# A change to a kernel

A Trainium2 kernel in raw Bass. Each change is traced through the code before it is run; then its result is given, and at the end why.

## The inputs

From the reference program:

~~~python
D_MODEL = 1024
BATCH = 1
SEQ = 512
DEPTH = 2
CHUNK = 64
N_MIXERS = 2
EPS = 1e-6
A_HEADS = 16
A_KV_HEADS = 4
A_GROUP = A_HEADS // A_KV_HEADS
A_HEAD_DIM = 64
A_WINDOW = 128
A_WIN_CHUNKS = A_WINDOW // CHUNK
A_BAND = A_WIN_CHUNKS * CHUNK
A_QKV_DIM = (A_HEADS + 2 * A_KV_HEADS) * A_HEAD_DIM
REL_BUCKETS = 32
REL_MAX_DIST = 128
B_HEADS = 4
B_KEY_DIM = D_MODEL // 2
B_VAL_DIM = D_MODEL
B_HK = B_KEY_DIM // B_HEADS
B_HV = B_VAL_DIM // B_HEADS
B_GATE_RANK = 16
B_GATE_NORM = 16.0
B_IN_DIM = 2 * B_KEY_DIM + 2 * B_VAL_DIM + B_GATE_RANK
D_FF = 2816
CONV_W = 3
N_A_LAYERS = (DEPTH + 1) // 2
N_B_LAYERS = DEPTH // 2
NEG = -1e30
kernel_name = "hybrid_swa_sink_gla_convffn"
_drawn_inputs = setup_inputs
def setup_inputs(seed: int = 0) -> dict:
    key = jax.random.key(seed)
    ks = jax.random.split(key, 20)
    f32 = jnp.float32
    nrm = lambda k, shape, scale: jax.random.normal(k, shape, f32) * scale
    return {
        "x": nrm(ks[0], (BATCH, SEQ, D_MODEL), 1.0),
        "mix_norm": 1.0 + nrm(ks[1], (DEPTH, D_MODEL), 0.05),
        "ffn_norm": 1.0 + nrm(ks[2], (DEPTH, D_MODEL), 0.05),
        "final_norm": 1.0 + nrm(ks[3], (D_MODEL,), 0.05),
        "rel_bias": nrm(ks[4], (REL_BUCKETS, A_HEADS), 0.5),
        "a_w_qkv": nrm(ks[5], (N_A_LAYERS, D_MODEL, A_QKV_DIM), D_MODEL ** -0.5),
        "a_sinks": nrm(ks[6], (N_A_LAYERS, A_HEADS), 0.5),
        "a_w_o": nrm(ks[7], (N_A_LAYERS, A_HEADS * A_HEAD_DIM, D_MODEL), (A_HEADS * A_HEAD_DIM) ** -0.5),
        "b_w_in": nrm(ks[8], (N_B_LAYERS, D_MODEL, B_IN_DIM), D_MODEL ** -0.5),
        "b_w_gate": nrm(ks[9], (N_B_LAYERS, B_GATE_RANK, B_KEY_DIM), B_GATE_RANK ** -0.5),
        "b_gate_bias": nrm(ks[10], (N_B_LAYERS, B_KEY_DIM), 0.1),
        "b_norm": 1.0 + nrm(ks[11], (N_B_LAYERS, B_HV), 0.05),
        "b_w_o": nrm(ks[12], (N_B_LAYERS, B_VAL_DIM, D_MODEL), B_VAL_DIM ** -0.5),
        "f_w_up": nrm(ks[13], (DEPTH, D_MODEL, 2 * D_FF), D_MODEL ** -0.5),
        "f_conv_w": nrm(ks[14], (DEPTH, CONV_W, D_FF), CONV_W ** -0.5),
        "f_conv_b": nrm(ks[15], (DEPTH, D_FF), 0.02),
        "f_w_down": nrm(ks[16], (DEPTH, D_FF, D_MODEL), D_FF ** -0.5),
    }
def setup_inputs(seed=0):
    import zlib
    import numpy as np
    out = dict(_drawn_inputs(seed))
    spreads = {}
    factors = {'a_sinks': 8.0, 'f_conv_b': 3.413}
    for name, (base, spread) in spreads.items():
        noise = np.random.default_rng([zlib.crc32(name.encode()), seed]).standard_normal(out[name].shape)
        drawn = base * np.exp(spread * noise) if base else spread * noise
        out[name] = __import__('jax').numpy.asarray(drawn.astype(out[name].dtype))
    for name, factor in factors.items():
        out[name] = (out[name] * factor).astype(out[name].dtype)
    return out
~~~

## The kernel

This version passes the check below. Parts that the changes do not touch are left out, as marked.

~~~python
from contextlib import ExitStack
import numpy as np
import concourse.bass as bass
from concourse import mybir
F32, F32R, U32 = mybir.dt.float32, mybir.dt.float32r, mybir.dt.uint32
ALU, ACT, AX = mybir.AluOpType, mybir.ActivationFunctionType, mybir.AxisListType
P = 128
T = 512
D = 1024
KT_D = D // P
FF = 2816
FT = FF // P
HALF = FT // 2
# ... lines 14 to 25 left out
SLOTS = 4
TH = T // 2
DVE_TILES = 6
A_K, A_V, A_Q, A_O = 0, 2, 4, 12
UP0, DOWN0 = 20, 64
B_V, B_Q, B_K, B_G, B_O = 80, 88, 92, 96, 104
UP1, DOWN1 = 112, 156
UP, DOWN = (UP0, UP1), (DOWN0, DOWN1)
# ... lines 34 to 36 left out
def trunk(nc, xT, gains, w_qkv, sinks, rel_bias, w_o, w_bin, w_ga, w_gate, b_norm, w_bo, w_up, conv_w, conv_b,
          w_down, onehot, ident, causal, causal_pair, out, bias_rows):
    with ExitStack() as ctx:
# ... lines 40 to 46 left out
        def sem(name):
            return ctx.enter_context(nc.semaphore(name))
        X = place("X", [P, KT_D, T])
        XH = place("XH", [P, KT_D, T], F32R)
        XL = place("XL", [P, KT_D, T], F32R)
        WH = place("WH", [P, SLOTS, HALF * P], F32R)
        slots_at = place_at[0]
        WRAW = place("WRAW", [P, SLOTS, HALF * P])
        WL = place("WL", [P, SLOTS, HALF * P], F32R, at=slots_at)
        R = place("R", [P, T])
# ... lines 57 to 65 left out
        CONVW = place("CONVW", [P, 2, FT, 3])
        CONVB = place("CONVB", [P, 2, FT])
# ... lines 68 to 84 left out
        AH = place("AH", [P, FT, T], F32R)
        AL = place("AL", [P, FT, T], F32R)
        GS = place("GS", [P, 2, T + 2])
        CV = place("CV", [P, 2, T])
# ... lines 89 to 127 left out
        fifth = {A_O + 4: (fifth_raw_a, fifth_hi_a, fifth_lo_a), B_O + 4: (fifth_raw_b, fifth_hi_b, fifth_lo_b)}
        ga_at = max(end_a, end_ffn, place_at[0])
        GA = place("GA", [P, KT_D, P], F32R, at=ga_at)
        AM = place("AM", [P, 2, 4, P], at=ga_at)
        KUT = place("KUT", [P, 4, P], at=ga_at + 4 * 2 * 4 * P)
        assert ga_at + 8 * KT_D * P <= nc.sbuf_usable_end
# ... lines 134 to 139 stand in the diff
        x_landed = [sem(f"x_landed{i}") for i in range(4)]
        gain_landed, rel_landed, consts = sem("gain_landed"), sem("rel_landed"), sem("consts")
        ones_set, eps_set = sem("ones_set"), sem("eps_set")
        small_set = sem("small_set")
        xh_ready, xl_ready = sem("xh_ready"), sem("xl_ready")
        sq_ready, ss_ready = sem("sq_ready"), sem("ss_ready")
        ms_done, std_ready, r_ready = sem("ms_done"), sem("std_ready"), sem("r_ready")
        tb_done, tb_ready, rows_out, bias_in = sem("tb_done"), sem("tb_ready"), sem("rows_out"), sem("bias_in")
        bias_ready, k_dup = sem("bias_ready"), sem("k_dup")
        vt_done, v_copied = sem("vt_done"), sem("v_copied")
        scores_done, s_ready, max_ready = sem("scores_done"), sem("s_ready"), sem("max_ready")
        exp_done, p_ready, pt_done, pt_ready = sem("exp_done"), sem("p_ready"), sem("pt_done"), sem("pt_ready")
        pv_done, oh_ready, ol_ready = sem("pv_done"), sem("oh_ready"), sem("ol_ready")
        dve_step = sem("dve_step")
        pool_step = sem("pool_step")
        c0_ready, c1_ready, conv_ready = sem("c0_ready"), sem("c1_ready"), sem("conv_ready")
        silu_ready, slr_ready, ah_ready, al_ready = sem("silu_ready"), sem("slr_ready"), sem("ah_ready"), sem("al_ready")
        gal_ready, ga_done, ga_ready = sem("gal_ready"), sem("ga_done"), sem("ga_ready")
        z_done, ln_ready, gk_ready, cum_done = sem("z_done"), sem("ln_ready"), sem("gk_ready"), sem("cum_done")
        act_step = sem("act_step")
        c_copied, d_ready, e_ready, epr_ready = sem("c_copied"), sem("d_ready"), sem("e_ready"), sem("epr_ready")
        vtt_done, vv_ready = sem("vtt_done"), sem("vv_ready")
        kd_ready, ku_ready, am_zero = sem("kd_ready"), sem("ku_ready"), sem("am_zero")
        carried = sem("carried")
        a_done, am_ready, kut_done, kut_ready = sem("a_done"), sem("am_ready"), sem("kut_done"), sem("kut_ready")
        u_done, st_ready, o_done, o_ready = sem("u_done"), sem("st_ready"), sem("o_done"), sem("o_ready")
        hsum_ready, hms_done, hstd_ready = sem("hsum_ready"), sem("hms_done"), sem("hstd_ready")
        sg_ready, y_ready, yh_ready, yl_ready = sem("sg_ready"), sem("y_ready"), sem("yh_ready"), sem("yl_ready")
        last_done, last_sq_ready = sem("last_done"), sem("last_sq_ready")
        diag_ready, r_spread = sem("diag_ready"), sem("r_spread")
        gained, pool_fin = sem("gained"), sem("pool_fin")
        fin_ready, out_written = sem("fin_ready"), sem("out_written")
# ... lines 172 to 177 stand in the diff
                s = u % SLOTS if isinstance(u, int) else first
                if not isinstance(u, int) or u >= SLOTS:
                    sp.wait_ge(unit_done, u - SLOTS + 1)
                sp.dma_start(WRAW[:, s, 0:k * P], src).then_inc(raw_landed[s], 16)
            def load_fifth(u, src):
                sp.wait_ge(hi_ready, u - SLOTS + 1)
                sp.dma_start(fifth[u][0][:], src).then_inc(raw_landed[0], 16)
            def load_all(u0, src, n, k):
                with sp.Fori(0, n - SLOTS + 1, SLOTS) as i:
                    for s in range(SLOTS):
                        sp.wait_ge(unit_done, i + (u0 + s - SLOTS + 1))
                        sp.dma_start(WRAW[:, s, 0:k * P], src[bass.ds(i + s, 1)].rearrange("a p c -> p (a c)"))\
                          .then_inc(raw_landed[s], 16)
            sp.dma_start(WRAW[:, 0, 0:D // 2], w_qkv[0, :, 0:D // 2]).then_inc(first_landed, 16)
            sp.dma_start(X[:, 0:2], xT[:, 0:2]).then_inc(x_landed[0], 16)
            sp.dma_start(WRAW[:, 0, D // 2:D], w_qkv[0, :, D // 2:D]).then_inc(raw_landed[0], 16)
# ... lines 194 to 196 left out
            for u in range(1, A_O):
                load(u, w_qkv[u], KT_D)
            for u in range(A_O, A_O + 4):
                load(u, w_o[u - A_O], KT_D)
            load_fifth(A_O + 4, w_o[4])
# ... lines 202 to 208 stand in the diff
            sp.wait_ge(vtt_done, 8)
            sp.wait_ge(kd_ready, 4)
            sp.wait_ge(ku_ready, 4)
            load_fifth(B_O + 4, w_bo[4])
# ... lines 213 to 219 stand in the diff
                for m0, m1 in pieces:
                    sp.wait_ge(fin_ready, DVE_TILES * half + m1)
                    sp.dma_start(out[:, m0:m1, tokens], X[:, m0:m1, tokens]).then_inc(out_written, 16)
                sp.wait_ge(pool_fin, (KT_D - DVE_TILES) * (half + 1))
                sp.dma_start(out[:, DVE_TILES:, tokens], X[:, DVE_TILES:, tokens]).then_inc(out_written, 16)
# ... lines 225 to 229 left out
        def _(pe):
            mm = nc.tensor.matmul
            def product(s, bank, hi, lo, kbs, wkb, start=True, stop=True, part_ready=None, wh=None, wl=None):
                wh, wl = wh or WH[:, s], wl or WL[:, s]
                last = None
                for n, kb in enumerate(kbs):
                    if part_ready is not None:
                        pe.wait_ge(part_ready[0], part_ready[1] + kb + 1)
                    c = (wkb + n) * P
                    for w, x in ((wh, hi), (wh, lo), (wl, hi)):
                        last = mm(PS[:, bank], w[:, c:c + P], x[:, kb],
# ... lines 241 to 248 stand in the diff
            def mean_square(st):
                pe.wait_ge(ss_ready, KT_D * (st + 1))
                mm(PS[:, B4], ONES[:], SS[:], start=True, stop=True).then_inc(ms_done, 1)
            def up_phase(layer, st):
                u0 = UP[layer]
                for j in range(4):
                    unit(u0 + j, j, XH, XL, part_ready=(xl_ready, KT_D * st))
                    if j == 0:
# ... lines 257 to 265 stand in the diff
                               start=half == 0, stop=half == 1)
            def down_phase(layer):
                u0 = DOWN[layer]
                for s in range(SLOTS):
# ... lines 270 to 276 stand in the diff
                            pe.wait_ge(al_ready, FT * layer + kb + 1)
                            for w, x in ((WH, AH), (WH, AL), (WL, AH)):
                                last = mm(PS[:, 0], w[:, 1, n * P:(n + 1) * P], x[:, kb], start=False,
# ... lines 280 to 289 stand in the diff
            product(0, 0, XH, XL, range(4, 8), 4, start=False, part_ready=(xl_ready, 0)).then_inc(unit_done, 1)
            pe.wait_ge(rel_landed, 32)
            mm(PS[0:A_HEADS, B5, 0:REL], RB[0:32, :], HOT[0:32, :], start=True, stop=True).then_inc(tb_done, 1)
            unit(1, 1, XH, XL)
            pe.wait_ge(lo_ready, 3)
            product(2, 2, XH, XL, range(0, 4), 0, stop=False)
            pe.wait_ge(ones_set, 1)
            mean_square(0)
            product(2, 2, XH, XL, range(4, 8), 4, start=False).then_inc(unit_done, 1)
            unit(3, 3, XH, XL)
            unit(4, 0, XH, XL)
# ... lines 301 to 304 left out
            for bank, half, first in V_TILES:
                for f in range(2):
                    c = half * 2 * P + f * P
                    last = nc.tensor.transpose(PS[:, bank, c:c + P], VT[:, f, first:first + P], IDENT[:])
            last.then_inc(vt_done, 1)
            unit(5, 1, XH, XL)
# ... lines 311 to 345 left out
            def out_part(u, kbs, hi, lo, start, stop):
                return product(u % 4, u % 4, hi, lo, kbs, kbs[0], start=start, stop=stop)
            for k in range(16):
                g, p = divmod(k, 4)
# ... lines 350 to 363 stand in the diff
                scores(k)
                if k >= 2:
                    turn_probs(k - 2)
                if k >= 3:
# ... lines 368 to 379 left out
            for u in range(A_O, A_O + 4):
                out_part(u, range(6, 8), OH, OL, False, True).then_inc(unit_done, 1)
            unit(A_O + 4, 0, OH, OL, wh=fifth[A_O + 4][1], wl=fifth[A_O + 4][2])
            for u in range(A_O + 5, A_O + 8):
                unit(u, u % 4, OH, OL)
# ... lines 385 to 387 left out
            for kb in range(KT_D):
                pe.wait_ge(xl_ready, 2 * KT_D + kb + 1)
                for x in (XH, XL):
                    last = mm(PS[:, B5], GA[:, kb], x[:, kb], start=kb == 0 and x is XH,
                              stop=kb == KT_D - 1 and x is XL)
# ... lines 393 to 409 left out
            def turn_values(j):
                pe.wait_ge(unit_evac, B_V + j + 1)
# ... lines 412 to 421 left out
            for j in range(16):
                unit(B_V + j, j % 4, XH, XL)
# ... lines 424 to 477 left out
            for h in range(BH):
                head_scores(h)
                u = B_G + 2 * h
                if h == 0:
                    pe.wait_ge(unit_evac, B_G)
                unit(u, u % 4, XH, XL, bank=0, banks=2)
# ... lines 484 to 497 stand in the diff
                    head_square(3)
                    pe.wait_ge(o_ready, 8)
                pe.wait_ge(yl_ready, 4)
                out_part(u, range(0, 4), YH, YL, True, False)
# ... lines 502 to 504 left out
            for u in range(B_O, B_O + 4):
                pe.wait_ge(yl_ready, 8)
                out_part(u, range(6, 8), YH, YL, False, True).then_inc(unit_done, 1)
            unit(B_O + 4, 0, YH, YL, wh=fifth[B_O + 4][1], wl=fifth[B_O + 4][2])
            for u in range(B_O + 5, B_O + 8):
                unit(u, u % 4, YH, YL)
# ... lines 511 to 517 stand in the diff
                    for w, x in ((WH, AH), (WH, AL), (WL, AH)):
                        last = mm(PS[:, END_BANKS[half][0], 0:TH], w[:, s, c:c + P], x[:, kb, half * TH:(half + 1) * TH],
                                  start=kb == 0 and w is WH and x is AH, stop=kb == FT - 1 and w is WL)
                return last
            def sums(half):
# ... lines 523 to 529 left out
                last.then_inc(ms_done, 1)
            def spread(half):
                for j in range(2):
                    t = 2 * half + j
                    pe.wait_ge(diag_ready, t + 1)
# ... lines 535 to 541 stand in the diff
            last_tile(1, range(5, 10))
            spread(0)
            last_tile(1, range(10, FT)).then_inc(last_done, 1)
            sums(1)
            spread(1)
# ... lines 547 to 561 stand in the diff
                A(XH[:, m:m + 1, :], X[:, m:m + 1, :], ACT.Copy, scale=GAIN[:, st, m:m + 1]).then_inc(xh_ready, 1)
            def x_square(st, m):
                if KT_D * st + m >= 2:
                    act.wait_ge(ss_ready, m + (KT_D * st - 1))
                A(SQ[:, m % 2], X[:, m], ACT.Square).then_inc(sq_ready, 1)
            def x_tile(st, m, m_even=None):
                par = m % 2 if m_even is None else m_even
                if not isinstance(m, int) or KT_D * st + m >= 2:
                    act.wait_ge(ss_ready, m + (KT_D * st - 1))
                tile = after_wait(m)
                if st < 4:
                    A(XH[:, tile, :], X[:, tile, :], ACT.Copy, scale=GAIN[:, st, tile]).then_inc(xh_ready, 1)
                A(SQ[:, par:par + 1, :], X[:, tile, :], ACT.Square).then_inc(sq_ready, 1)
            def std(st):
                act.wait_ge(ms_done, st + 1)
                A(STD[:], PS[:, B4], ACT.Sqrt, bias=EPSC[:], scale=1.0 / D).then_inc(std_ready, 1)
            def ffn_step(layer, m, par, before=None, after=None):
                u, f = UP[layer] + 2 * m, FT * layer + m
                act.wait_ge(unit_evac, u + 1)
                tile = after_wait(m)
                A(CV[:, par], GS[:, par, 2:T + 2], ACT.Identity, bias=CONVB[:, layer, tile],
                  scale=CONVW[:, layer, tile, 2]).then_inc(c0_ready, 1)
                if after:
                    after()
                act.wait_ge(conv_ready, f + 1)
                A(CV[:, par], CV[:, par], ACT.Silu).then_inc(silu_ready, 1)
                act.wait_ge(unit_evac, u + 2)
                tile = after_wait(m)
                nc.scalar.copy(AH[:, tile, :], AC[:, par:par + 1, :]).then_inc(ah_ready, 1)
            def ffn(layer, st):
                u0, d0 = UP[layer], DOWN[layer]
                for j in range(2):
                    act.wait_ge(unit_evac, u0 - 1 + j)
                    x_tile(st, 6 + j)
                    hi_unit(u0 + 2 + j)
# ... lines 597 to 603 stand in the diff
                            act.wait_ge(raw_landed[s + 1], landed)
                            nc.scalar.copy(WH[:, s + 1, 0:D], WRAW[:, s + 1, 0:D]).then_inc(hi_ready, 1)
                        ffn_step(layer, i + (j - 1), j, after=second)
                hi_unit(d0)
                ffn_step(layer, FT - 2, 0, after=lambda: hi_unit(d0 + 1))
                hi_unit(d0 + 2)
# ... lines 610 to 622 stand in the diff
                x_tile(st + 1, 6)
                if d0 + 16 < DOWN1:
                    hi_unit(d0 + 17)
                    hi_unit(d0 + 18)
                if st + 1 < 4:
                    act.wait_ge(unit_evac, d0 + 16)
# ... lines 629 to 633 left out
            nc.scalar.copy(WARM[:, 0:1], EPSC[:])
            act.wait_ge(first_landed, 16)
            nc.scalar.copy(WH[:, 0, 0:D // 2], WRAW[:, 0, 0:D // 2]).then_inc(first_hi, 1)
            act.wait_ge(gain_landed, 16)
            for m in range(KT_D):
# ... lines 639 to 641 left out
                if m == 1:
                    act.wait_ge(raw_landed[0], 16)
                    nc.scalar.copy(WH[:, 0, D // 2:D], WRAW[:, 0, D // 2:D]).then_inc(hi_ready, 1)
                if m in (3, 5):
                    x_square(0, (m - 3) // 2)
            hi_unit(1)
            for m in range(2, KT_D):
                x_square(0, m)
                if m == 3:
                    hi_unit(2)
                if m == 6:
                    hi_unit(3)
                if m == 5:
                    act.wait_ge(tb_done, 1)
                    nc.scalar.copy(TB[0:A_HEADS, :], PS[0:A_HEADS, B5, 0:REL]).then_inc(tb_ready, 1)
# ... lines 657 to 661 left out
            hi_unit(4)
            hi_unit(5)
# ... lines 664 to 683 left out
            hi_unit(6)
            act.wait_ge(vt_done, 1)
            for bank, tiles in ((B5, V[:, 0, 0:2]), (B6, V[:, 0, 2:4]), (B7, V[:, 1, 1:3]), (B4, V[:, 1, 3:4])):
                n = 2 if bank != B4 else 1
                nc.scalar.copy(tiles, PS[:, bank, 0:2 * P * n].rearrange("p (t f) -> p t f", t=n)).then_inc(v_copied, 1)
            hi_unit(7)
            def softmax_exp(k):
# ... lines 691 to 693 left out
                for i in range(4):
                    A(PB[:, k % 2, i], SB[:, k % 2, i], ACT.Exp, bias=NM[:, k % 2, i:i + 1],
                      accum_out=SUM[:, k % 2, i:i + 1])
                A(ES[:, k % 2], SM[:, k % 2], ACT.Exp).then_inc(exp_done, 1)
            def probs_copy(k):
# ... lines 699 to 701 left out
                nc.scalar.copy(PT[:, k % 2], PS[:, B6].rearrange("p (i c) -> p i c", i=4)).then_inc(pt_ready, 1)
# ... lines 703 to 707 left out
            def o_hi(k):
                act.wait_ge(pv_done, k + 1)
                nc.scalar.copy(o_tiles(OH, k), o_view(k)).then_inc(oh_ready, 1)
            for k in range(16):
# ... lines 712 to 717 left out
                if k % 2 == 0 and k <= 8:
                    hi_unit(8 + k // 2)
                elif 9 <= k <= 12 and k != 10:
                    hi_unit(k + 3 if k > 9 else 13)
                elif k == 14:
# ... lines 723 to 734 left out
            def decays(h):
                act.wait_ge(cum_done, h + 1)
                nc.scalar.copy(EU[:, h], PS[:, B6 + h % 2]).then_inc(c_copied, 1)
                A(EP[:, h], PS[:, B6 + h % 2], ACT.Exp, scale=1.0 / GATE_NORM)
                A(EN[:, h], PS[:, B6 + h % 2], ACT.Exp, scale=-1.0 / GATE_NORM).then_inc(e_ready, 1)
                act.wait_ge(d_ready, h + 1)
                A(EU[:, h], EU[:, h], ACT.Exp, scale=1.0 / GATE_NORM)
                A(DEC[:, h], CL[:, h], ACT.Exp, scale=1.0 / GATE_NORM).then_inc(ln_ready, 1)
# ... lines 743 to 746 left out
            def gates(t0):
                for t in (t0, t0 + 1):
                    act.wait_ge(z_done, t + 1)
                    A(GT[:, t, 0], PS[:, B6 + t % 2], ACT.Abs).then_inc(act_step, 1)
                for t in (t0, t0 + 1):
                    act.wait_ge(act_step, 3 * t0 + 2)
                    A(GT[:, t, 0], GT[:, t, 0], ACT.Exp, scale=-1.0).then_inc(act_step, 1)
                for t in (t0, t0 + 1):
                    act.wait_ge(act_step, 3 * t0 + 4)
                    A(GT[:, t, 1], GT[:, t, 0], ACT.Ln, bias=1.0).then_inc(act_step, 1)
# ... lines 757 to 765 left out
            def head_keys(h):
                act.wait_ge(kut_done, h + 1)
                nc.scalar.copy(KUT[:], PS[:, B5].rearrange("p (i c) -> p i c", i=4)).then_inc(kut_ready, 1)
            def head_outputs(h):
                for vt, o in ((0, EN), (1, EU)):
                    act.wait_ge(o_done, 2 * h + vt + 1)
                    nc.scalar.copy(o[:, h], PS[:, 2 + vt]).then_inc(act_step, 1)
                    if h >= 1 and vt == 0:
                        act.wait_ge(hms_done, h)
                    A(SQ[:, vt], PS[:, 2 + vt], ACT.Square).then_inc(o_ready, 1)
            def head_std(h):
# ... lines 777 to 779 left out
                A(STD[:], PS[:, B4], ACT.Sqrt, bias=EPSC[:], scale=1.0 / HV).then_inc(hstd_ready, 1)
            def silu(j):
                act.wait_ge(unit_evac, B_G + j + 1)
                A(SG[:, j], SG[:, j], ACT.Silu).then_inc(sg_ready, 1)
            def head_hi(h):
                for vt in range(2):
                    act.wait_ge(y_ready, 2 * h + vt + 1)
                    nc.scalar.copy(YH[:, 2 * h + vt], (EN if vt == 0 else EU)[:, h]).then_inc(yh_ready, 1)
            for h in range(BH):
                u = B_G + 2 * h
                hi_unit(u + 3)
# ... lines 791 to 796 left out
                hi_unit(u + 4)
# ... lines 798 to 800 left out
            hi_unit(B_O + 3)
            head_std(3)
            head_hi(3)
            hi_unit(B_O + 4)
            for m in range(6):
                act.wait_ge(unit_evac, B_O + m + 1)
                x_tile(3, m)
                if m >= 1:
                    hi_unit(B_O + 4 + m)
            ffn(1, 3)
            A(WARM[:, 1:2], EPSC[:], ACT.Sqrt)
            last = KT_D - 1
            for m in range(DVE_TILES, last):
                A(X[:, m], X[:, m], ACT.Copy, scale=GAIN[:, 4, m:m + 1]).then_inc(gained, 1)
            for half in range(2):
                tokens = slice(half * TH, (half + 1) * TH)
                act.wait_ge(last_sq_ready, half + 1)
                A(X[:, last, tokens], X[:, last, tokens], ACT.Copy, scale=GAIN[:, 4, last:last + 1]).then_inc(gained, 1)
                act.wait_ge(ms_done, 5 + half)
                A(RMS[:, 2 * half:2 * half + 2], PS[:, END_BANKS[half][1], 0:2], ACT.Sqrt, bias=EPSC[:],
                  scale=1.0 / D).then_inc(std_ready, 1)
        @block.vector
        def _(dve):
# ... lines 824 to 829 left out
            def lo(u, s, k):
                dve.wait_ge(hi_ready, u + 1)
                tt(WL[:, s, 0:k * P], WRAW[:, s, 0:k * P], WH[:, s, 0:k * P].bitcast(F32), ALU.subtract)\
                    .then_inc(lo_ready, 1)
            def lo_unit(u):
                if u in fifth:
                    raw, high, low = fifth[u]
                    dve.wait_ge(hi_ready, u + 1)
                    tt(low[:], raw[:], high[:].bitcast(F32), ALU.subtract).then_inc(lo_ready, 1)
                else:
                    lo(u, u % 4, ksize(u))
            def tile_of(m):
                return slice(m, m + 1) if isinstance(m, int) else bass.ds(m, 1)
            def x_lo(st, m):
                tile = tile_of(m)
                dve.wait_ge(xh_ready, m + (KT_D * st + 1))
                stt(XL[:, tile, :], X[:, tile, :], GAIN[:, st, tile], XH[:, tile, :].bitcast(F32),
                    ALU.mult, ALU.subtract).then_inc(xl_ready, 1)
            def x_add(u_last, m, bank, n=1):
                tile = tile_of(m)
                dve.wait_ge(unit_done, u_last + 1)
                tt(X[:, tile, :], PS[:, bank:bank + 1], X[:, tile, :], ALU.add).then_inc(unit_evac, n)
            def inverse_rms(st):
                dve.wait_ge(std_ready, st + 1)
                nc.vector.reciprocal(R[:], STD[:]).then_inc(r_ready, 1)
                dve.wait_ge(r_ready, st + 1)
            def ffn_step(layer, m, par, mid=None, after=None):
                u, f = UP[layer] + 2 * m, FT * layer + m
                tile = tile_of(m)
                gate, up = (0, 1) if par == 0 else (2, 3)
                dve.wait_ge(unit_done, u + 1)
                tt(GS[:, par, 2:T + 2], PS[:, gate], R[:], ALU.mult).then_inc(unit_evac, 1)
                if mid:
                    mid()
                dve.wait_ge(c0_ready, f + 1)
                stt(CV[:, par], GS[:, par, 1:T + 1], CONVW[:, layer, tile, 1], CV[:, par], ALU.mult, ALU.add)\
                    .then_inc(c1_ready, 1)
                dve.wait_ge(c1_ready, f + 1)
                stt(CV[:, par], GS[:, par, 0:T], CONVW[:, layer, tile, 0], CV[:, par], ALU.mult, ALU.add)\
                    .then_inc(conv_ready, 1)
                if after:
                    after()
                dve.wait_ge(unit_done, u + 2)
                dve.wait_ge(slr_ready, f + 1)
                tt(AC[:, par], PS[:, up], CV[:, par], ALU.mult).then_inc(unit_evac, 1)
                dve.wait_ge(ah_ready, f + 1)
                tt(AL[:, tile, :], AC[:, par:par + 1, :], AH[:, tile, :].bitcast(F32), ALU.subtract).then_inc(al_ready, 1)
            def ffn(layer, st):
                u0, d0 = UP[layer], DOWN[layer]
                for j in range(2):
                    x_add(u0 - 2 + j, 6 + j, 2 + j)
                    x_lo(st, 6 + j)
                    lo_unit(u0 + 2 + j)
                nc.vector.memset(GS[:, :, 0:2], 0.0)
                inverse_rms(st)
                with dve.Fori(1, FT - 1, 2) as i:
                    for j in range(2):
                        s = 2 * j
# ... lines 888 to 903 stand in the diff
                    x_add(d0 + 2 * m + 1, m, 2 * (m % 2), 2)
                    if st + 1 < 4:
                        x_lo(st + 1, m)
                        lo_unit(d0 + 17 + (m - 6))
            first = slice(0, D // 2)
            dve.wait_ge(first_hi, 1)
            tt(WL[:, 0, first], WRAW[:, 0, first], WH[:, 0, first].bitcast(F32), ALU.subtract).then_inc(first_lo, 1)
            dve.wait_ge(gain_landed, 16)
            for m in range(KT_D):
# ... lines 913 to 915 left out
                if m == 1:
                    rest = slice(D // 2, D)
                    dve.wait_ge(hi_ready, 1)
                    tt(WL[:, 0, rest], WRAW[:, 0, rest], WH[:, 0, rest].bitcast(F32), ALU.subtract).then_inc(lo_ready, 1)
            for u in range(1, 4):
                lo_unit(u)
            inverse_rms(0)
            for t in range(2):
                dve.wait_ge(unit_done, A_K + t + 1)
                for half in range(2):
                    rows = slice(64 * half, 64 * half + 64)
                    last = tt(KT[rows, 2 * t + half, half], PS[rows, t], R[rows], ALU.mult)
                last.then_inc(unit_evac, 1)
                if t:
                    lo_unit(4)
            for t in range(2):
                dve.wait_ge(unit_done, A_V + t + 1)
                tt(VT[:, t], PS[:, 2 + t], R[:], ALU.mult).then_inc(unit_evac, 1)
                lo_unit(5 + t)
            def queries(u):
                dve.wait_ge(unit_done, u + 1)
                by_chunk = lambda t: t.rearrange("p (c q) -> p c q", q=CHUNK)
                a = CHUNK * (u % 2)
                tt(QT[:, (u - A_Q) // 2 % 2, :, a:a + CHUNK], by_chunk(PS[:, u % 4]), by_chunk(R[:]), ALU.mult)\
# ... lines 940 to 942 left out
            lo_unit(7)
            queries(A_Q + 1)
            def softmax_max(k):
# ... lines 946 to 953 left out
                stt(items(SB[:, b].rearrange("p i c -> p (i c)")), items(PS[:, B4 + b]), A_SCALE, bias,
                    ALU.mult, ALU.add).then_inc(s_ready, 1)
# ... lines 956 to 961 left out
                ts(NM[:, b], MX[:, b], -1.0, None, ALU.mult).then_inc(max_ready, 1)
            def softmax_divide(k):
                b = k % 2
                dve.wait_ge(exp_done, k + 1)
                link(tt(RD[:, b], SUM[:, b], ES[:, b], ALU.add))
                link(nc.vector.reciprocal(RD[:, b], RD[:, b]))
                tt(PB[:, b], PB[:, b], RD[:, b].unsqueeze(2).to_broadcast([P, 4, P]), ALU.mult).then_inc(p_ready, 1)
# ... lines 969 to 974 left out
            for k in range(16):
# ... lines 976 to 981 left out
                if k % 2 == 0 and 2 <= k <= 10:
                    lo_unit(7 + k // 2)
                elif 11 <= k <= 13:
                    lo_unit(k + 2)
# ... lines 986 to 989 left out
            lo_unit(A_O + 4)
            o_lo(14)
            o_lo(15)
            for m in range(6):
                x_add(A_O + m, m, m % 4)
                x_lo(1, m)
                if m >= 1:
                    lo_unit(A_O + 4 + m)
# ... lines 998 to 1016 left out
            for j in range(16):
                u = B_V + j
                dve.wait_ge(unit_done, u + 1)
                if j < 8:
                    if j >= 2:
                        dve.wait_ge(vtt_done, j - 1)
                    tt(VTT[:, j % 2], PS[:, j % 4], R[:], ALU.mult).then_inc(unit_evac, 1)
                elif j < 12:
                    h = j - 8
                    dve.wait_ge(epr_ready, h + 1)
                    stt(EP[:, h], PS[:, j % 4], B_SCALE, EP[:, h], ALU.mult, ALU.mult).then_inc(unit_evac, 1)
                else:
# ... lines 1029 to 1031 left out
                    tt(KS[:, h % 2], PS[:, j % 4], R[:], ALU.mult).then_inc(unit_evac, 1)
                    dve.wait_ge(unit_evac, u + 1)
                    dve.wait_ge(ln_ready, h + 1)
                    tt(EN[:, h], KS[:, h % 2], EN[:, h], ALU.mult).then_inc(kd_ready, 1)
                    link(tt(DEC2[:, h], *by_pair(DEC[:, h]), ALU.mult))
                lo_unit(u + 3)
# ... lines 1038 to 1049 left out
            def states(h):
                for p in range(3):
# ... lines 1052 to 1055 left out
                    else:
                        dve.wait_ge(st_ready, 3 * h + p)
                        stt(S[:, p + 1], S[:, p], DEC2[:, h, p:p + 1], u, ALU.mult, ALU.add).then_inc(st_ready, 1)
            def head_norm(h):
                dve.wait_ge(hstd_ready, h + 1)
                link(nc.vector.reciprocal(STD[:], STD[:]))
                for vt, o in ((0, EN), (1, EU)):
                    link(stt(o[:, h], o[:, h], BNORM[:, vt:vt + 1], STD[:], ALU.mult, ALU.mult))
                    dve.wait_ge(sg_ready, 2 * h + vt + 1)
                    tt(o[:, h], o[:, h], SG[:, 2 * h + vt], ALU.mult).then_inc(y_ready, 1)
# ... lines 1066 to 1069 left out
            for h in range(BH):
                u = B_G + 2 * h
                mask(h)
                lo_unit(u + 3)
                if h >= 2:
                    head_lo(h - 2)
                dve.wait_ge(unit_done, u + 1)
                tt(SG[:, 2 * h], PS[:, 0], R[:], ALU.mult).then_inc(unit_evac, 1)
                states(h)
                dve.wait_ge(unit_done, u + 2)
                tt(SG[:, 2 * h + 1], PS[:, 1], R[:], ALU.mult).then_inc(unit_evac, 1)
                if h >= 1:
                    head_norm(h - 1)
                lo_unit(u + 4)
            head_lo(2)
            lo_unit(B_O + 3)
            head_norm(3)
            head_lo(3)
            lo_unit(B_O + 4)
            for m in range(6):
                x_add(B_O + m, m, m % 4)
                x_lo(3, m)
                if m >= 1:
                    lo_unit(B_O + 4 + m)
            ffn(1, 3)
            dve.wait_ge(ss_ready, KT_D * 5 - 2)
            for half in range(2):
# ... lines 1097 to 1099 left out
                link(tt(last, PS[:, END_BANKS[half][0], 0:TH], last, ALU.add))
                tt(SQ[:, 1, tokens], last, last, ALU.mult).then_inc(last_sq_ready, 1)
# ... lines 1102 to 1104 left out
                for t in (2 * half, 2 * half + 1):
                    ts(STD[:, t * P:(t + 1) * P], IDENT[:], RMS[:, t:t + 1], None, ALU.mult).then_inc(diag_ready, 1)
                dve.wait_ge(r_spread, half + 1)
                spread = PS[:, END_BANKS[half][2], 0:TH]
                for m in range(DVE_TILES):
                    if m == 1:
                        nc.vector.tensor_copy(R[:, tokens], spread).then_inc(r_ready, 1)
                        dve.wait_ge(r_ready, 5 + half)
                    stt(X[:, m, tokens], X[:, m, tokens], GAIN[:, 4, m:m + 1], R[:, tokens] if m else spread,
                        ALU.mult, ALU.mult).then_inc(fin_ready, 1)
        @block.gpsimd
        def _(pool):
# ... lines 1117 to 1121 left out
            def sum_square(st, m, par=None):
                par = m % 2 if par is None else par
                pool.wait_ge(sq_ready, m + (KT_D * st + 1))
                if isinstance(m, int) and m == 0:
# ... lines 1126 to 1128 left out
                    pool.wait_ge(ss_ready, KT_D * st + 1)
                else:
                    nc.gpsimd.tensor_tensor(SS[:], SS[:], SQ[:, par], ALU.add).then_inc(ss_ready, 1)
                    pool.wait_ge(ss_ready, m + (KT_D * st + 1))
            def ffn(layer, st):
# ... lines 1134 to 1145 stand in the diff
            nc.gpsimd.memset(EPSC[:], EPS).then_inc(eps_set, 1)
            pool.wait_ge(eps_set, 1)
            link(nc.gpsimd.memset(WG[0:LO, :], 0.0))
            link(nc.gpsimd.memset(KT[64:P, :, 0], 0.0))
            nc.gpsimd.memset(KT[0:64, :, 1], 0.0).then_inc(small_set, 1)
# ... lines 1151 to 1168 left out
            pool.wait_ge(unit_done, B_V)
            nc.gpsimd.memset(GAT[0:32, :], 1.0).then_inc(small_set, 2)
            pool.wait_ge(small_set, 3)
            for h in range(BH):
# ... lines 1173 to 1175 left out
                nc.gpsimd.tensor_tensor(EP[:, h], EP[:, h], R[:], ALU.mult).then_inc(epr_ready, 1)
# ... lines 1177 to 1180 left out
            for h in range(BH):
                pool.wait_ge(unit_evac, B_K + h + 1)
                pool.wait_ge(ln_ready, h + 1)
                nc.gpsimd.tensor_tensor(EU[:, h], EU[:, h], KS[:, h % 2], ALU.mult).then_inc(ku_ready, 1)
                pool.wait_ge(ku_ready, h + 1)
            def head_sum(h):
                pool.wait_ge(o_ready, 2 * h + 2)
                nc.gpsimd.tensor_tensor(SQ[:, 0], SQ[:, 0], SQ[:, 1], ALU.add).then_inc(hsum_ready, 1)
                pool.wait_ge(hsum_ready, h + 1)
            for h in range(BH):
# ... lines 1191 to 1193 left out
                for n, (t, j) in enumerate(((EU, 0), (EP, 1))):
                    half = pairs(t[:, h])[:, :, j]
                    nc.gpsimd.tensor_tensor(half, half, decay[:, :, 1 - j:2 - j].to_broadcast([P, 4, CHUNK]), ALU.mult)\
# ... lines 1197 to 1204 left out
            for half in range(2):
# ... lines 1206 to 1208 left out
                for i, m in enumerate(range(DVE_TILES, KT_D)):
                    nc.gpsimd.tensor_tensor(X[:, m, tokens], X[:, m, tokens], R[:, tokens], ALU.mult).then_inc(pool_fin, 1)
# ... lines 1211 to 1213 left out
    half, exact = 16, 8
# ... lines 1215 to 1230 left out
def kernel(x, mix_norm, ffn_norm, final_norm, rel_bias, a_w_qkv, a_sinks, a_w_o, b_w_in, b_w_gate, b_gate_bias,
# ... lines 1232 to 1244 left out
    w_up = np.stack([_units(f_w_up[n].reshape(D, 2, FT, P).transpose(0, 2, 1, 3).reshape(D, 2 * FF), KT_D)
# ... lines 1246 to 1266 left out
~~~

## The check

Each version is built for the chip and then run in the instruction-level simulator with its race detector on. The run must end, and the outputs must be finite and agree with the reference within bounds. A version can fail by a data race, a semaphore race, a deadlock, NaN or inf, wrong values, a read of memory that it has not written, or a refusal by the build. The simulator fills memory that was never written with NaN and refuses most reads of bytes that still belong to an earlier tile. The race detector takes semaphore waits and drains, with what follows from them, as order. Queue order serves between TensorE's matmuls and transposes, except in the row-tile case below; on another engine it does not order a compute instruction's write after an earlier compute instruction's read, whatever the distance. It also counts as data races, when nothing orders them, two engines on one PSUM bank and 32-partition quadrant, reads included; two matmuls from different row tiles of one tiling mode into one bank and quadrant; and two Pool instructions in which different Q7 cores both read or both write the same 16 partitions, the cores being counted from each operand's start partition. A wait on an engine's compute instruction covers its earlier compute instructions. Most reads of SBUF or PSUM bytes last written under another tensor's name are refused, padding included.

## Change 1, to the kernel above

~~~diff
--- before.py
+++ after.py
@@ -134,6 +134,8 @@
         PS = ctx.enter_context(nc.psum_tensor("PS", [P, 8, T], F32))
         raw_landed = [sem(f"raw_landed{s}") for s in range(SLOTS)]
         hi_ready, lo_ready = sem("hi_ready"), sem("lo_ready")
+        hi_landed = [sem(f"hi_landed{s}") for s in range(SLOTS)]
+        lo_landed = [sem(f"lo_landed{s}") for s in range(SLOTS)]
         unit_done = sem("unit_done")
         unit_evac = sem("unit_evac")
         first_landed, first_hi, first_lo = sem("first_landed"), sem("first_hi"), sem("first_lo")
@@ -172,6 +174,10 @@
         block = ctx.enter_context(nc.Block())
         def ksize(u):
             return HALF if DOWN0 <= u < B_V or u >= DOWN1 else KT_D
+        def lo_count(u, downs=0):
+            if isinstance(u, int):
+                downs = 16 * ((u >= B_V) + (u >= DOWN1 + 16))
+            return u + (1 - downs)
         @block.sync
         def _(sp):
             def load(u, src, k, first=False):
@@ -202,7 +208,6 @@
             for u in range(A_O + 5, UP0):
                 load(u, w_o[u - A_O], KT_D)
             load_all(UP0, w_up[0], 2 * FT, KT_D)
-            load_all(DOWN0, w_down[0], 2 * KT_D, HALF)
             load_all(B_V, w_bin, 24, KT_D)
             for u in range(B_O, B_O + 4):
                 load(u, w_bo[u - B_O], KT_D)
@@ -213,7 +218,6 @@
             for u in range(B_O + 5, UP1):
                 load(u, w_bo[u - B_O], KT_D)
             load_all(UP1, w_up[1], 2 * FT, KT_D)
-            load_all(DOWN1, w_down[1], 2 * KT_D, HALF)
             stores = 0
             for half, pieces in enumerate((((0, 3), (3, 5)), ((0, 1), (1, 3), (3, 5)))):
                 tokens = slice(half * TH, (half + 1) * TH)
@@ -241,8 +245,8 @@
                                   start=start and n == 0 and w is wh and x is hi,
                                   stop=stop and n == len(kbs) - 1 and w is wl)
                 return last
-            def unit(u, s, hi, lo, bank=None, banks=4, **kw):
-                pe.wait_ge(lo_ready, u + 1)
+            def unit(u, s, hi, lo, bank=None, banks=4, downs=0, **kw):
+                pe.wait_ge(lo_ready, lo_count(u, downs))
                 if not isinstance(u, int) or u >= 4:
                     pe.wait_ge(unit_evac, u - banks + 1)
                 product(s, s if bank is None else bank, hi, lo, range(KT_D), 0, **kw).then_inc(unit_done, 1)
@@ -257,9 +261,11 @@
                         mean_square(st)
                 with pe.Fori(4, 2 * FT, 4) as i:
                     for s in range(SLOTS):
-                        unit(i + (u0 + s), s, XH, XL)
-            def down_unit(u, s, half):
-                pe.wait_ge(lo_ready, u + 1)
+                        unit(i + (u0 + s), s, XH, XL, downs=16 * layer)
+            def down_lo(layer, j, s):
+                pe.wait_ge(lo_landed[s], 4 * j + (64 * layer + 16 - 4 * s))
+            def down_unit(u, j, s, half, layer):
+                down_lo(layer, j, s)
                 if half == 0:
                     pe.wait_ge(unit_evac, u - 3)
                 return product(s, s & 2, AH, AL, range(half * HALF, half * HALF + HALF), 0,
@@ -270,7 +276,7 @@
                     if s == 0:
                         pe.wait_ge(al_ready, FT * layer + HALF)
                     if s == 1:
-                        pe.wait_ge(lo_ready, u0 + 2)
+                        down_lo(layer, s, s)
                         last = None
                         for n in range(HALF):
                             kb = HALF + n
@@ -280,10 +286,10 @@
                                           stop=n == HALF - 1 and w is WL)
                         last.then_inc(unit_done, 1)
                     else:
-                        down_unit(u0 + s, s, s % 2).then_inc(unit_done, 1)
+                        down_unit(u0 + s, s, s, s % 2, layer).then_inc(unit_done, 1)
                 with pe.Fori(4, 2 * KT_D - (4 if layer else 0), 4) as i:
                     for s in range(SLOTS):
-                        down_unit(i + (u0 + s), s, s % 2).then_inc(unit_done, 1)
+                        down_unit(i + (u0 + s), i + s, s, s % 2, layer).then_inc(unit_done, 1)
             pe.wait_ge(first_lo, 1)
             product(0, 0, XH, XL, range(0, 4), 0, stop=False, part_ready=(xl_ready, 0))
             pe.wait_ge(lo_ready, 1)
@@ -350,14 +356,14 @@
                 if g < 3:
                     u = A_Q + 2 + k // 2
                     if k % 2 == 0:
-                        pe.wait_ge(lo_ready, u + 1)
+                        pe.wait_ge(lo_ready, lo_count(u))
                         pe.wait_ge(unit_evac, u - 3)
                     last = out_part(u, range(4 * (k % 2), 4 * (k % 2) + 4), XH, XL, k % 2 == 0, k % 2 == 1)
                     if k % 2 == 1:
                         last.then_inc(unit_done, 1)
                 else:
                     u = A_O + p
-                    pe.wait_ge(lo_ready, u + 1)
+                    pe.wait_ge(lo_ready, lo_count(u))
                     pe.wait_ge(unit_evac, u - 3)
                     pe.wait_ge(ol_ready, 8)
                     out_part(u, range(0, 4), OH, OL, True, False)
@@ -484,14 +490,14 @@
                 head_keys(h)
                 if h >= 1:
                     head_square(h - 1)
-                pe.wait_ge(lo_ready, u + 2)
+                pe.wait_ge(lo_ready, lo_count(u + 1))
                 pe.wait_ge(unit_evac, u)
                 product((u + 1) % 4, 1, XH, XL, range(0, 4), 0, stop=False)
                 state_updates(h)
                 product((u + 1) % 4, 1, XH, XL, range(4, 8), 4, start=False).then_inc(unit_done, 1)
                 outputs(h)
             for u in range(B_O, B_O + 4):
-                pe.wait_ge(lo_ready, u + 1)
+                pe.wait_ge(lo_ready, lo_count(u))
                 if u == B_O:
                     pe.wait_ge(unit_evac, B_O)
                 if u == B_O + 2:
@@ -511,7 +517,7 @@
             up_phase(1, 3)
             down_phase(1)
             for s in range(2):
-                down_unit(DOWN1 + 12 + s, s, s).then_inc(unit_done, 1)
+                down_unit(DOWN1 + 12 + s, 12 + s, s, s, 1).then_inc(unit_done, 1)
             def last_tile(half, kbs):
                 for kb in kbs:
                     s, c = 2 + kb // HALF, kb % HALF * P
@@ -535,7 +541,8 @@
                     last = mm(PS[:, END_BANKS[half][2], j * P:(j + 1) * P], ONES[:], STD[:, t * P:(t + 1) * P],
                               start=True, stop=True)
                 last.then_inc(r_spread, 1)
-            pe.wait_ge(lo_ready, DOWN1 + 16)
+            down_lo(1, 14, 2)
+            down_lo(1, 15, 3)
             last_tile(0, range(FT)).then_inc(last_done, 1)
             last_tile(1, range(0, 5))
             sums(0)
@@ -547,15 +554,24 @@
         @block.scalar
         def _(act):
             A = nc.scalar.activation
-            def hi(u, s, turn, k):
-                act.wait_ge(raw_landed[s], 16 * turn + 16)
+            def raw_count(u):
+                return 16 * (u // 4 + 1) - 64 * (u >= B_V)
+            def minus_hi(layer, s, landed):
+                act.wait_ge(hi_landed[s], landed)
+                A(WL[:, s], WH[:, s].bitcast(F32), ACT.Copy, scale=-1.0).then_inc(hi_ready, 1)
+            def hi(u, s, landed, k):
+                act.wait_ge(raw_landed[s], landed)
                 nc.scalar.copy(WH[:, s, 0:k * P], WRAW[:, s, 0:k * P]).then_inc(hi_ready, 1)
             def hi_unit(u):
-                if u in fifth:
-                    act.wait_ge(raw_landed[0], 16 * (u // 4) + 16)
+                if DOWN0 <= u < B_V or u >= DOWN1:
+                    layer = int(u >= DOWN1)
+                    j = u - DOWN[layer]
+                    minus_hi(layer, j % 4, 16 * (j // 4 + 1) + 64 * layer)
+                elif u in fifth:
+                    act.wait_ge(raw_landed[0], raw_count(u))
                     nc.scalar.copy(fifth[u][1][:], fifth[u][0][:]).then_inc(hi_ready, 1)
                 else:
-                    hi(u, u % 4, u // 4, ksize(u))
+                    hi(u, u % 4, raw_count(u), ksize(u))
             def after_wait(m):
                 return slice(m, m + 1) if isinstance(m, int) else bass.ds(act.snap(m), 1)
             def x_hi(st, m):
@@ -597,7 +613,7 @@
                 std(st)
                 with act.Fori(1, FT - 1, 2) as i:
                     for j in range(2):
-                        s, landed = 2 * j, 8 * i + (4 * u0 + 24)
+                        s, landed = 2 * j, 8 * i + (4 * u0 + 24 - 64 * layer)
                         act.wait_ge(raw_landed[s], landed)
                         nc.scalar.copy(WH[:, s, 0:D], WRAW[:, s, 0:D]).then_inc(hi_ready, 1)
                         def second(s=s, landed=landed):
@@ -610,13 +626,11 @@
                 ffn_step(layer, FT - 1, 1, after=lambda: hi_unit(d0 + 3))
                 with act.Fori(1, KT_D - 1, 2) as i:
                     for j in range(2):
-                        s, landed = 2 * j, 8 * i + (4 * d0 + 24)
-                        act.wait_ge(raw_landed[s], landed)
-                        nc.scalar.copy(WH[:, s], WRAW[:, s]).then_inc(hi_ready, 1)
+                        s, landed = 2 * j, 8 * i + (64 * layer + 24)
+                        minus_hi(layer, s, landed)
                         act.wait_ge(unit_evac, 2 * i + (d0 + 2 * j))
                         x_tile(st + 1, i + (j - 1), j)
-                        act.wait_ge(raw_landed[s + 1], landed)
-                        nc.scalar.copy(WH[:, s + 1], WRAW[:, s + 1]).then_inc(hi_ready, 1)
+                        minus_hi(layer, s + 1, landed)
                 if d0 + 16 < DOWN1:
                     hi_unit(d0 + 16)
                 act.wait_ge(unit_evac, d0 + 14)
@@ -888,16 +902,13 @@
                         ffn_step(layer, i + (j - 1), j,
                                  mid=lambda: lo(2 * i + (u0 + 2 * j + 2), s, KT_D),
                                  after=lambda: lo(2 * i + (u0 + 2 * j + 3), s + 1, KT_D))
-                ffn_step(layer, FT - 2, 0, mid=lambda: lo_unit(d0), after=lambda: lo_unit(d0 + 1))
-                ffn_step(layer, FT - 1, 1, mid=lambda: lo_unit(d0 + 2), after=lambda: lo_unit(d0 + 3))
+                ffn_step(layer, FT - 2, 0)
+                ffn_step(layer, FT - 1, 1)
                 with dve.Fori(1, KT_D - 1, 2) as i:
                     for j in range(2):
-                        s = 2 * j
-                        lo(2 * i + (d0 + 2 * j + 2), s, HALF)
                         x_add(2 * i + (d0 + 2 * j - 1), i + (j - 1), 2 * j, 2)
                         if st + 1 < 4:
                             x_lo(st + 1, i + (j - 1))
-                        lo(2 * i + (d0 + 2 * j + 3), s + 1, HALF)
                 for m in (6, 7) if st + 1 < 4 else (6,):
                     if m == 6 and st + 1 < 4:
                         lo_unit(d0 + 16)
@@ -1134,12 +1145,37 @@
                 for j in range(2):
                     sum_square(st, 6 + j)
                 pool.wait_ge(r_ready, st + 1)
-                with pool.Fori(0, FT, 2) as i:
+                def gate(f, j):
+                    pool.wait_ge(silu_ready, f + (FT * layer + 1))
+                    nc.gpsimd.tensor_tensor(CV[:, j], CV[:, j], R[:], ALU.mult).then_inc(slr_ready, 1)
+                    pool.wait_ge(slr_ready, f + (FT * layer + 1))
+                def load_hi(j):
+                    u, s = DOWN[layer] + j, j % 4
+                    pool.wait_ge(unit_done, u - SLOTS + 1)
+                    pool.dma_start(WH[:, s], w_down[layer, j]).then_inc(hi_landed[s], 16)
+                def load_lo(j):
+                    u, s = DOWN[layer] + j, j % 4
+                    pool.wait_ge(hi_ready, u + 1)
+                    pool.dma_start(WL[:, s], w_down[layer, j], accum_op=ALU.add).then_inc(lo_landed[s], 16)
+                with pool.Fori(0, FT - 2, 2) as i:
                     for j in range(2):
-                        pool.wait_ge(silu_ready, i + (FT * layer + j + 1))
-                        nc.gpsimd.tensor_tensor(CV[:, j], CV[:, j], R[:], ALU.mult).then_inc(slr_ready, 1)
-                        pool.wait_ge(slr_ready, i + (FT * layer + j + 1))
+                        gate(i + j, j)
+                gate(FT - 2, 0)
+                load_hi(0)
+                load_hi(1)
+                load_lo(0)
+                gate(FT - 1, 1)
+                load_lo(1)
+                load_hi(2)
+                load_hi(3)
+                load_lo(2)
+                load_lo(3)
                 for m in range(KT_D if st + 1 < 4 else KT_D - 1):
+                    if m < KT_D - 2:
+                        load_hi(4 + 2 * m)
+                        load_hi(5 + 2 * m)
+                        load_lo(4 + 2 * m)
+                        load_lo(5 + 2 * m)
                     sum_square(st + 1, m)
             nc.gpsimd.memset(ONES[:], 1.0).then_inc(ones_set, 1)
             pool.wait_ge(ones_set, 1)
~~~

### Trace

1. Hunks in order.
- New semaphores `hi_landed[0..3]` and `lo_landed[0..3]`.
- `lo_count(u, downs)`: the expected `lo_ready` value once down units stop counting.
- SP loses both `load_all(DOWN…)` calls, so down weights no longer use WRAW or `raw_landed`.
- PE: `unit` waits on `lo_count`. Down units and the final tile wait on `lo_landed[s]` through `down_lo`. `up_phase` passes `downs=16 * layer`.
- ACT: `raw_count` subtracts 64 from B_V on. `minus_hi` writes WL = -WH after `hi_landed`. `hi_unit` routes down units to it. The up loop's `landed` loses 64 per layer, and the down loop uses `minus_hi`.
- DVE: down `lo` calls are removed around the last two ffn steps and in the down loop.
- Pool: `gate`, `load_hi` (DMA w_down to WH) and `load_lo` (accumulating DMA w_down into WL). The gate loop is cut to FT-2, then gates and loads are interleaved.

2. `lo_ready` arithmetic. Layer 0 leaves out its 16 down units.
- Unit 63 gives count 64. Unit 80 gives `80 + 1 - 16` = 65.
- Unit 112 gives 97. In the loop `i + 112 + s` with downs=16, i=4, s=0 waits for 101, and unit 116 is the 101st lo.
- The last up unit, 155, waits for 140 = 156 - 16.
The counts agree.

3. `raw_landed` arithmetic. UP0 starts at 20 and slot 0 holds 5 units before it.
- For u=64..79 four loads per slot vanish. Unit 80 becomes load 17 of slot 0 and needs 16*17 = 272; `raw_count(80)` = 16*21 - 64 = 272.
- Layer 1 loop, i=1: 8 + 448 + 24 - 64 = 416. `raw_count(116)` = 480 - 64 = 416. At i=19 it is 560, and unit 152 gives 16*39 - 64 = 560.
- Fifth slot, u=108: 16*28 - 64 = 384, and `load_fifth` still adds 16 on slot 0.
No count is off.

4. `hi_landed` and `lo_landed`.
- `minus_hi` for j=0 waits for 16. The loop waits for 32, 48, 64 at i=1, 3, 5, matching j=4..7, 8..11, 12..15. Layer 1 adds 64.
- `down_lo`: j=0, s=0 gives 16; j=7, s=3 gives 28 + 16 - 12 = 32; j=15, s=3 gives 64. All are right.
Each increment for a slot follows the previous one's consumption through `unit_done`, so two DMAs do not share a slot's count in flight.

5. Are the bytes ordered?
- `load_hi(0)` waits `unit_done >= DOWN - 3`, so unit DOWN-4, the last reader of WH and WL slot 0, is finished. DVE's `lo` for that unit precedes it through `lo_ready`.
- ACT writes WL after `hi_landed`, so after the same point. `load_lo` waits `hi_ready >= u + 1`, which that ACT instruction increments.
- PE waits `lo_landed`, behind which lie both the WH DMA and the negation. All 11*128 columns of WH and WL are written.
The chain is closed on bytes.

6. Operand legality. The WH and WL destinations are F32R. The Trainium skill's DMA page ties cast and accumulate during DMA to the GpSimd queue and says a float32r destination always casts; these DMAs are on `pool`. Whether the builder accepts accumulate together with that cast is not stated by the skill. No printed line refuses it.

7. Does each producer issue before its consumer blocks? First trip, layer 0, d0 = 64, FT = 22.
- ACT runs `Fori(1, FT - 1, 2)`, i = 1, 3, …, 19, with `ffn_step(layer, i + (j - 1), j, …)`, covering m = 0..19. Each step increments `silu_ready` once, so it stands at 20 when the loop ends.
- The next ACT lines, which the diff leaves in place, are `hi_unit(d0)` and then `ffn_step(layer, FT - 2, 0, after=lambda: hi_unit(d0 + 1))`.
- `hi_unit(64)` is now `minus_hi(0, 0, 16)`, starting with `act.wait_ge(hi_landed[0], 16)`.

8. Who raises `hi_landed[0]`? Only `load_hi` on Pool.
- Pool's `Fori(0, FT - 2, 2)` runs i = 0..18 and gates f = 0..19, needing `silu_ready` up to 20. That is available, so the loop ends.
- Then comes `gate(FT - 2, 0)`, which executes `pool.wait_ge(silu_ready, 20 + 0 + 1)`, that is 21. Only after it comes `load_hi(0)`.
- The 21st `silu_ready` increment belongs to ACT's `ffn_step(layer, 20, …)`, which stands after `hi_unit(d0)` in ACT's stream.

9. Could anything break that circle? The only printed increment of `silu_ready` is in ACT's `ffn_step`. It comes after that step's `conv_ready` wait, and the step cannot be reached while ACT is held on `hi_landed[0]`. Each engine's stream is executed in order with its waits; no other block issues `load_hi`. Before the change, `hi_unit(d0)` waited on `raw_landed[0]`, filled by SP, which did not depend on silu. So ACT waits for Pool's DMA and Pool waits for ACT's silu 21. The cycle depends on no timing.

10. Does the rest stop too? DVE's `ffn_step(20)` waits `c0_ready >= 21` from ACT. PE's `down_phase` waits `lo_landed[0] >= 16`. SP's `load_all(B_V…)` waits `unit_done >= 77`. None can proceed.

11. The second pair has the same order without harm of its own. ACT's `hi_unit(d0 + 1)` sits in step 20 before silu 21, while Pool issues `load_hi(1)` after gate 20: again the wrong order. `hi_unit(d0 + 2)` comes before silu 22, while `load_hi(2)` follows `gate(FT - 1, 1)`: also circular. Correction to this step's opening: these placements are further instances of the fault, merely met later.

12. Weighing. Before the end of layer 0's up phase the changed counts all agree, and no new DMA is issued, so no new race can come first. The fault certain on every schedule is the ACT/Pool cycle at `hi_unit(DOWN0)` against `gate(20, 0)`. The only rival is a build refusal of the casting, accumulating DMA, for which no printed support exists. The forecast is a deadlock.

Verdict before the run: it deadlocks (chance of passing: 3 in 100).

### Result

The version deadlocked.

~~~text
DeadlockException: Deadlock detected!
simulate(): machine quiescent with 18 timeline(s) still parked — deadlock:
  core 0 I-1445: parked on SemWait { wait: SyncWait { sync_type: semaphore, id: 110, ant_name: Some("lo_landed0"), wait_mode: sem_ge_imm, wait_value: Some(16), wait_reg: None }, receive_overhead_ns: 12 }
  core 0 I-4109: parked on SemWait { wait: SyncWait { sync_type: semaphore, id: 106, ant_name: Some("hi_landed0"), wait_mode: sem_ge_imm, wait_value: Some(16), wait_reg: None }, receive_overhead_ns: 8 }
  core 0 I-5140: parked on SemWait { wait: SyncWait { sync_type: semaphore, id: 156, ant_name: Some("c0_ready"), wait_mode: sem_ge_imm, wait_value: Some(21), wait_reg: None }, receive_overhead_ns: 7 }
[cut]
~~~

## Trying a fix

Steps 7, 8 and 11 found it: I-4109's wait for 16 on `hi_landed0` is ACT's, I-5140's for 21 on `c0_ready` DVE's, I-1445's on `lo_landed0` PE's; the other lines are cut. Pool's order must put each `load_hi` before the gate whose silu follows its negation.

~~~diff
--- before.py
+++ after.py
@@ -1161,13 +1161,13 @@
                     for j in range(2):
                         gate(i + j, j)
-                gate(FT - 2, 0)
                 load_hi(0)
                 load_hi(1)
                 load_lo(0)
-                gate(FT - 1, 1)
+                gate(FT - 2, 0)
                 load_lo(1)
                 load_hi(2)
                 load_hi(3)
                 load_lo(2)
+                gate(FT - 1, 1)
                 load_lo(3)
                 for m in range(KT_D if st + 1 < 4 else KT_D - 1):
~~~

Units DOWN-4 to DOWN-1 need evacuations only through tile 19, so the four `load_hi` waits need no later gate. `load_lo(2)` needs the negation after step 20, hence gate 20 first; `load_lo(3)` needs one before silu 22. The semaphore counts do not change. The remaining risk is what the deadlock hid: the accumulating DMA into float32r may round the residual away, or the down loop may show a race. A pass is likelier than not. Chance of passing: 76 in 100.

The patched version passed the check.

The run confirms that the order of Pool's stream was the fault: the message is gone and the values agree with the reference (the patched version was not run on a chip). The patch cures the cycle and keeps the whole change. Gate 20 now also stands behind the waits of `load_hi(0)`, `load_hi(1)` and `load_lo(0)`, all of which are met before ACT can raise silu 21. Moving ACT's negations behind their steps would be another place to mend; no run tested the Pool lines one by one.

## Why change 1 failed

The deciding rule comes from the code: an increment that stands behind a wait in one stream cannot serve a stream that supplies that wait only after using the increment. Before the change the weights came through SP, whose waits for the first four down units asked for finished units that need no gate past 19. A chip would hang too (not run); the Trainium skill's page on hangs lists unsatisfiable semaphore waits as a cause.

The trace in hindsight. The forecast before the first run was right, by the true cause; steps 7 and 8 decided it. Step 11 opens falsely: "without harm of its own"; its pair is a cycle itself, as the step's end admits. It leaves out `hi_unit(d0 + 3)`, run before silu 22 while `load_hi(3)` followed the gate needing 22. Step 9 says too much in that SP "did not depend on silu": SP's load of unit 64 waited for `unit_done` 61, and unit 60 waits for `unit_evac` 57, which lies behind silu 18. That load did not need silu 21, so the circle stands. The patched version has none of these cycles. The recounted waits 65, 101, 140, 272, 416, 560 and 384 hold. Step 6 left open whether the build takes the accumulating DMA into float32r; the build of the failing version settles that, and the pass of the patched version shows the values within bounds in the simulator.

To carry over. When a load moves to an engine that also does compute gated by another engine, list both streams in order, loop exits included. Check that every load stands before any wait that its consumer satisfies only after using the load.
